# A change to a kernel

A Trainium2 kernel in raw Bass. Each change is traced through the code before it is run; then its result is given, and at the end why.

## The inputs

From the reference program:

~~~python
D_MODEL = 1024
BATCH = 1
SEQ = 128
DEPTH = 2
DEC_BATCH = 1
DEC_SEQ = 256
PAST_LEN = 128
GRID_W = 64
N_HEADS = 8
N_KV_HEADS = 4
HEAD_DIM = 64
KV_GROUP = N_HEADS // N_KV_HEADS
ROPE_THETA = 10000.0
Q_BLOCK = 128
ATTN_Q_W = N_HEADS * HEAD_DIM
ATTN_KV_W = N_KV_HEADS * HEAD_DIM
GMLP_GROUPS = 4
GMLP_CHUNK = 128
GMLP_GROUP_W = 128
GMLP_W = GMLP_GROUPS * GMLP_GROUP_W
DN_HEADS = 4
DN_DK = 128
DN_DV = 128
DN_W = DN_HEADS * DN_DV
DN_CHUNK = 64
CONV_K = 5
N_DIR = 2
N_BRANCH = 3
BRANCH_W = 512
IN_SIZES = (ATTN_Q_W, ATTN_KV_W, ATTN_KV_W, GMLP_W, GMLP_W, 3 * DN_W, N_DIR * DN_HEADS, N_DIR * DN_HEADS, DN_W, N_BRANCH * D_MODEL)
IN_W = sum(IN_SIZES)
FFN_DIM = 2816
N_EXPERTS = 8
TOP_K = 2
EXPERT_DIM = 1408
N_MOD = 6
EPS = 1e-6
kernel_name = 'hybrid_diffusion_prefix_trunk_step'
~~~

The reference program's inputs, by name, type and shape:

~~~text
x_prompt: float32 [1, 128, 1024]
x_sample: float32 [1, 256, 1024]
cache_attn_k: float32 [1, 2, 128, 4, 64]
cache_attn_v: float32 [1, 2, 128, 4, 64]
state_delta: float32 [1, 2, 2, 4, 128, 128]
c: float32 [1, 1024]
c_ctx: float32 [1024]
ada_w: float32 [2, 1024, 6144]
ada_b: float32 [2, 6144]
norms: float32 [2, 4, 1024]
w_in: float32 [2, 1024, 7184]
qk_norm: float32 [2, 2, 64]
gmlp_norm: float32 [2, 512]
gmlp_ws: float32 [2, 4, 128, 128]
gmlp_bs: float32 [2, 4, 128]
dn_conv: float32 [2, 5, 1536]
dn_a_log: float32 [2, 2, 4]
dn_dt_bias: float32 [2, 2, 4]
dn_norm: float32 [2, 128]
w_branch: float32 [2, 3, 512, 1024]
w_out: float32 [2, 1024, 1024]
ffn_w_gate: float32 [1, 1024, 2816]
ffn_w_up: float32 [1, 1024, 2816]
ffn_w_down: float32 [1, 2816, 1024]
moe_router: float32 [1, 1024, 8]
moe_w_gate: float32 [1, 8, 1024, 1408]
moe_w_up: float32 [1, 8, 1024, 1408]
moe_w_down: float32 [1, 8, 1408, 1024]
~~~

## The kernel

This version passes the check below. Parts that the changes do not touch are left out, as marked.

~~~python
import math
from contextlib import ExitStack
import numpy as np
import concourse.bass as bass
from concourse import mybir
F32 = mybir.dt.float32
F32R = mybir.dt.float32r
BF16 = mybir.dt.bfloat16
U32 = mybir.dt.uint32
I32 = mybir.dt.int32
ALU = mybir.AluOpType
ACT = mybir.ActivationFunctionType
AX = mybir.AxisListType
P = 128
D = 1024
KT = D // P
DEPTH = 2
CTX, LAT = 128, 256
TOK = CTX + LAT
# ... lines 20 to 26 left out
NE, ED = 8, 1408
EPS = 1e-6
TOP_K, SLOTS = 2, P
SIDE, REST = 64, 6
VISITS = ((0, None), (1, 0), (None, 1), (2, 2), (None, 3), (3, None))
N_SIDE = 1 + max(s for _, s in VISITS if s is not None)
N_FIX = NE - sum(item is None for item, _ in VISITS)
FIRST = 1 + max(item for item, _ in VISITS if item is not None)
MAX_ITEMS = N_FIX + REST
NI = MAX_ITEMS + 1 + N_SIDE * SIDE // SLOTS
SIDE0 = (MAX_ITEMS + 1) * SLOTS
BY_RANK = ((0, None), (1, 0), (2, 2), (3, None), (4, None), (5, None), (None, 3), (None, 1))
def expert_at(item, side):
    return item if item is not None else MAX_ITEMS + 1 + side // 2
def rank_tables():
    at = [expert_at(item, side) for item, side in BY_RANK]
    first = [SLOTS * item - 1 if item is not None else SIDE0 + SIDE * side - 1 for item, side in BY_RANK]
    room = [SLOTS * (item is not None) + SIDE * (side is not None) for item, side in BY_RANK]
    jump = [SIDE0 + SIDE * side - SLOTS - 1 - f if item is not None and side is not None else 0
            for f, (item, side) in zip(first, BY_RANK)]
    return np.array([at, first, room, jump])
# ... lines 48 to 54 left out
SEG = ((0, 0, CTX), (1, CTX, TOK))
T_QKV, T_BA, T_A, T_BT, T_UV, T_G, T_Z = 0, 12, 13, 19, 20, 26, 50
# ... lines 57 to 73 stand in the diff
ADA_DONE = {3: (1, 0), 5: (2, 1), 9: (4, 2), 11: (5, 3)}
Y_RT = 5
PER = dict(proj_mm=N_PROJ, proj_ev=N_PROJ, x_rt=6, x_dg=6, xt_p=16, h_a=8, h_d=8, h_hi=16, h_v=16,
# ... lines 77 to 87 left out
           w_up=57, p_lo=20, v_lo=37, half_mm=4)
# ... lines 89 to 125 left out
def build(nc, cst_d, x_prompt, x_sample, cache_k, cache_v, state_in, c, c_ctx, ada_w, ada_b, norms, w_in, qk_norm,
# ... lines 127 to 129 left out
    with ctx:
# ... lines 131 to 143 left out
        GT = sb_at("gates", 24 * TOK)
        CV = sb_at("conv", 12 * COUT)
        KK_ = sb("ktok", NT * 512)
        OT = sb_at("oT", 12 * TOK)
        RX = sb_at("work", 10240)
# ... lines 149 to 159 left out
        gates = v3(GT[:, :], 24)
# ... lines 161 to 197 left out
        def lane4(first):
            return [RX[:, first + 256 * x:first + 256 * (x + 1)].rearrange("p (h n) -> p h n", h=DNH) for x in range(2)]
        def dir4(first):
            return [v3(RX[:, first + 512 * d:first + 512 * (d + 1)], DNH) for d in range(2)]
        d_mq = [RX[:, 512 * x:512 * (x + 1)] for x in range(2)]
# ... lines 203 to 207 left out
        D_KWs = RX[:, 5120:6144].rearrange("p (d h n) -> p d h n", d=2, h=DNH)
        CH = slice(0, CHUNK), slice(CHUNK, P)
        def lane_bank(b, x, half=0):
            return v3(B[b + 3 * x][:, 256 * half:256 * (half + 1)], DNH)
        def kw_bank(half):
            return B[3 + 3 * half][:, :].rearrange("p (d h n) -> p d h n", d=2, h=DNH)
        def wo_upper(name):
# ... lines 215 to 222 stand in the diff
            raise ValueError(spot)
        state = RX[:, 6144:7168].rearrange("p (d h e) -> p d h e", d=2, h=DNH)
        osum = v3(OT[:, 3072:4608], NT)
        dn_rows = OT[:, 4096:4608]
# ... lines 227 to 229 left out
        sgb = v3(RX[:, 6144:6912], 2)
        ringS = upper("ring_split", "ring", 0, NSLOT * SLOT)
        hT_hi = v3(upper("hT_hi", "work", 7168, KT * TOK)[:, :], KT)
        hT_lo = v3(upper("hT_lo", "hT", 0, KT * TOK)[:, :], KT)
# ... lines 234 to 236 left out
        hid_hi = v3(upper("hid_hi", "gates", 0, FG * TOK)[:, :], FG)
        hid_lo = v3(upper("hid_lo", "conv", 0, FG * TOK)[:, :], FG)
        hidf = v3(GT[:, FG * TOK:FG * TOK + 2 * TOK], 2)
        ada_buf = RX[:, 6144:7168]
        o_hi, o_lo = v3(upper("o_hi", "work", 1536, 12 * TOK)[:, :], 12), v3(upper("o_lo", "oT", 0, 12 * TOK)[:, :], 12)
        wb_hi = [v3(upper(n, w, f, 12 * 256)[:, :], 12) for n, w, f in (("wb_hi_a", "work", 7168), ("wb_hi_b", "hT", 0))]
        merged_hi, merged_lo = (v3(upper(n, w, f, KT * TOK)[:, :], KT) for n, w, f in (("merged_hi", "gates", 0), ("merged_lo", "conv", 1536)))
# ... lines 244 to 262 left out
        xslots, yslots = (nc.dram_tensor(n, (NI * SLOTS, D), F32, kind="Internal").ap() for n in ("xslots", "yslots"))
# ... lines 264 to 271 left out
        before, item = v3(route[:, 2 * P:2 * P + NE * NE], NE), route[:, 2 * P + NE * NE:2 * P + NE * NE + NI]
# ... lines 273 to 303 left out
        def set_end(units):
            return ADA_SET[units[-1]] + 1
# ... lines 306 to 329 left out
        banks = ctx.enter_context(nc.psum_tensor("bank", [P, 8 * 512], F32))
        B = [banks[:, 512 * i:512 * (i + 1)] for i in range(8)]
# ... lines 332 to 334 left out
        S = {n: sem(n) for n in PER}
        (cst_in, mask_in, rows_in, x_in, bf_ok, rt_mm, rt_ev, side_out, sc_ok, ada_mm, ada_ev, ada_t, ada_cp, mod_ok, lw_in, cache_in, parked,
         unparked, kv_out, st_out, st_in, y_out, gu_g, gu_u, gu_s, gu_f, gu_hi, gu_h, w_hi, w_lo, down_mm, rl_mm, rl_e, ht_mm, ht_ev, route_in,
         ots_full, mw_hi, mv_lo, th_mm, hh_ok, hl_ok, ga_lo, mg_mm, msg_ok, mh_ok, ga_mm, ga_ev, dn_mm, yt_ok,
         route_ok, s_zero, zero_out, rows0, rows1, rows2, xs_in, ys_out, y_a, y_s, xo_ev, sp_turn, act_step, dve_step, pool_step) = (sem(n) for n in (
# ... lines 340 to 383 left out
        def sides_before(v):
            return sum(s is not None for _, s in VISITS[:v])
# ... lines 386 to 392 left out
        def wait(eng, name, layer, n):
            if PER[name] * layer + n > 0:
                eng.wait_ge(S[name], PER[name] * layer + n)
# ... lines 396 to 403 left out
        WIN_END = [4, 8, 12, T_A + 3, T_A + 6, T_UV + 3, T_UV + 6] + [T_G + 4 * (i + 1) for i in range(6)] + [T_Z + 3]
# ... lines 405 to 411 stand in the diff
                order += [(kind, layer, i) for i in range(first, last) for kind in (("w", "w_hi") if 7 <= i < 14 else ("w",))]
            if layer == 0:
                order += [(kind, i) for i in range(FF_GU + FF_DN) for kind in ("ff", "ff_hi")][:-1]
            order += [("ada", n) for n in at["n4"]]
        U_MOE = len(order)
        issue = list(range(U_MOE))
        for at in ADA_AT:
            u = order.index(("ada", at["wo"][0]))
# ... lines 420 to 422 left out
        WIN_END = [4, 8, 12, T_A + 3, T_A + 6, T_UV + 3, T_UV + 6] + [T_G + 4 * (i + 1) for i in range(6)] + [T_Z + 3]
# ... lines 424 to 430 left out
        def wblock(layer, i, m, split=False):
            s0 = slot(at_ring("w", layer, i)) * SLOT
            return v3((ringS if split else ring)[:, s0:s0 + SLOT], KT)[:, :, P * m:P * (m + 1)]
        def raw_unit(layer, i, split=False):
            s0 = slot(at_ring("w", layer, i)) * SLOT
            return v3((ringS if split else ring)[:, s0:s0 + (12 * 256 if i < 18 else SLOT)], 12 if i < 18 else KT)
        def upper_block(layer, i, m):
            if i < 7:
                return granules[:, m]
            s0 = slot(at_ring("w_hi", layer, i)) * SLOT
# ... lines 441 to 445 left out
        def lo_n(i, m):
            q = 4 * i + m
            return 0 if q == 0 else q - 1 if q < 4 else q if q < 16 else q - 15 if q < 28 else q - 36 if i == 13 else q - 15
        def feature_bank(n):
            return B[(n if n < T_G else n + 1) % 2]
        def token_bank(n):
            u, t = divmod(n - (T_A if n < T_BT else T_UV if n < T_G else T_Z), NT)
            return (0, 1, 4)[t] if u % 2 == 0 else (5, 6, 4)[t]
        def splits_by(pair, spot):
            late = {"uw": 26, "ws0": 27, "so0": 28, "ws1": 28}
            return late[spot] if pair == 2 and spot in late else min(24, filled(pair, spot) + 3)
        def dmas(unit):
            if unit < U_MOE and order[unit][0] in ("ff_hi", "w_hi"):
                return 0
            return 2 if unit < U_MOE and order[unit][0] == "ff" and order[unit][1] < FF_GU else 1
        def full(unit):
            return 16 * sum(dmas(u) for u in range(unit % NSLOT, unit + 1, NSLOT))
        def freed(eng, unit):
            if unit < NSLOT:
                return
            kind, *at = order[unit - NSLOT]
            if kind == "ada":
                eng.wait_ge(ada_mm, at[0] + 1)
            elif kind in ("w", "w_hi"):
# ... lines 470 to 482 left out
        def branch_done(m, b):
            first = ((0, 0), (0, 1), (1, 0), (1, 1), (0, 2), (1, 2))
# ... lines 485 to 487 left out
        FF_LOOP = 4
# ... lines 489 to 549 left out
        def parts_to(j, first=0):
# ... lines 551 to 600 left out
        def _(sp):
# ... lines 602 to 606 left out
            for u in issue:
                kind, *at = order[u]
                if u == 1:
                    sp.wait_ge(rows_in, 96)
# ... lines 611 to 627 stand in the diff
                    layer, i = divmod(at[0], ADA_U)
                    load(u, wslot(u, KT, 512), ada_w[layer, :, 512 * i:512 * (i + 1)].rearrange("(k p) n -> p k n", p=P))
                elif kind == "w":
# ... lines 631 to 640 left out
                elif kind in ("ff_hi", "w_hi"):
# ... lines 642 to 666 left out
            def store_out(i):
                for half in range(2):
                    sp.wait_ge(yt_ok, 2 * i + half + 1)
                    sp.dma_start(slot_rows(yslots, i)[:, 512 * half:512 * (half + 1)], ytok[:, 512 * half:512 * (half + 1)]).then_inc(ys_out, 16)
            def side_load(s):
                sp.dma_start(side_xs, slot_rows(xslots, MAX_ITEMS + 1 + s // 2)).then_inc(xs_in, 16)
            def rows_load(v):
                n_item, n_side = following(v)
                sp.wait_ge(ga_mm, 2 * n_item)
                sp.dma_start(xs, slot_rows(xslots, n_item)).then_inc(xs_in, 16)
# ... lines 677 to 716 left out
            with sp.Fori(FIRST, n_items) as i:
                e = sp.value_load(table[0:1, bass.ds(i, 1)], min_val=0, max_val=NE - 1)
                for j in range(M_GU + M_DN):
# ... lines 720 to 725 left out
                    if j == M_SLOT:
                        store_out(i - 1)
                        sp.wait_ge(ga_mm, 2 * i + 2)
                        sp.dma_start(xs, slot_rows(xslots, i + 1)).then_inc(xs_in, 16)
# ... lines 730 to 735 left out
        def _(pool):
# ... lines 737 to 748 left out
            pool.dma_start(RX[:, 6144:6144 + NMASK], cst_d[:, NRES:NRES + NMASK]).then_inc(mask_in, 16)
            for layer in range(DEPTH):
                wait(pool, "xk", layer, 0)
                if layer == 0:
                    first = at_ring("w", 0, 0)
                    pool.wait_ge(s_slot[slot(first)], full(first))
# ... lines 755 to 783 left out
                nc.gpsimd.memset(state, 0.0).then_inc(s_zero, 1)
                pool.wait_ge(s_zero, layer + 1)
                wait(pool, "kvt_ev", layer, 6)
                wait(pool, "beg", layer, 1)
                for pair in range(3):
# ... lines 789 to 811 left out
                    wait(pool, "d_uu", layer, 5 * pair + LAST)
# ... lines 813 to 826 left out
            pool.wait_ge(zero_out, 16 * DEPTH)
# ... lines 828 to 833 left out
            for t in range(NT):
                for j in range(TOP_K):
                    pool.indirect_dma_start(xslots, row_at(t, j), h2tok[:, t], None).then_inc(moved[t], 16)
# ... lines 837 to 839 left out
            for s in range(N_SIDE):
# ... lines 841 to 844 left out
                for x in range(2):
                    pool.dma_start(yslots[r0:r0 + SIDE, 512 * x:512 * (x + 1)], side_y[s % 2][CH[x]]).then_inc(side_out, 16)
# ... lines 847 to 853 left out
            for t in range(NT):
                for j in range(TOP_K):
                    pool.indirect_dma_start(yrow[j][:, t], None, yslots, row_at(t, j)).then_inc(moved[t], 16)
# ... lines 857 to 860 left out
        def _(pe):
# ... lines 862 to 871 left out
            def ada_quad(n, half, b):
                u, s = at_ring("ada", n), ADA_SET[n]
                c, c_last = n - ADA_SETS[s][0], len(ADA_SETS[s]) - 1
                if half == 0:
                    arrived(u)
                    if c == 0 and s:
                        pe.wait_ge(ada_cp, s)
                for j in range(ADA_G):
                    k = ADA_G * half + j
                    last = mm(B[b][ADA_M * j:ADA_M * (j + 1), :], scP[:, k, ADA_W - 2 - 2 * c:ADA_W - 2 - 2 * c + ADA_M],
                              wslot(u, KT, 512)[:, k], start=half == 0 and c == 0, stop=half == 1 and c == c_last)
                if half == 1:
                    last.then_inc(ada_mm, 1)
            def ada_turn(units, b, buf):
                w = 2 * len(units)
                pe.wait_ge(ada_ev, set_end(units))
                for m in range(4):
                    last = mm(B[b][:, w * m:w * (m + 1)], buf[:, m * P:(m + 1) * P], ada_sel[:, 0:w], start=True, stop=True)
                last.then_inc(ada_t, 1)
            def keep_warm(b, n, t=0):
                for _ in range(n):
                    mm(B[b][:, t * P:(t + 1) * P], ident, ident, start=True, stop=True)
            def ada_quads(units, b, between=()):
                for i, n in enumerate(units):
                    if i < len(between):
                        keep_warm(7, between[i])
                    for half in range(2):
                        ada_quad(n, half, b)
# ... lines 900 to 918 left out
            def bank_free(layer, n):
                wait(pe, "proj_ev", layer, n - 1)
            def feature_step(layer, n, i, m, k):
                out, hi, lo = feature_bank(n)[:, 0:TOK], upper_block(layer, i, m)[:, k], wblock(layer, i, m, True)[:, k]
                mm(out, hi, hT_hi[:, k], start=k == 0, stop=False)
                mm(out, hi, hT_lo[:, k], start=False, stop=False)
                last = mm(out, lo, hT_hi[:, k], start=False, stop=k == KT - 1)
                if k == KT - 1:
                    last.then_inc(S["proj_mm"], 1)
            def feature_tile(layer, n):
# ... lines 929 to 931 left out
                wait(pe, "p_lo" if n else "v_lo", layer, lo_n(n // 4, n % 4) + 1)
# ... lines 933 to 936 left out
            def token_tiles(layer, n, i, between=None, after=()):
                for g in range(2):
                    wait(pe, "v_lo" if 4 <= i < 7 else "p_lo", layer, lo_n(i, 2 * g + 1) + 1)
# ... lines 940 to 946 left out
                    for t in range(NT):
                        if g == 0 and T_A <= n < T_A + 3:
                            wait(pe, "proj_ev", layer, T_A)
                        elif g == 0 and n == T_Z and t == NT - 1:
                            wait(pe, "s_or", layer, 6)
                        elif g == 0 and n == T_UV and t == 0:
                            wait(pe, "proj_ev", layer, T_UV)
                        elif g == 0 and n < T_G:
                            wait(pe, "proj_ev", layer, n + t - 2 if n < T_BT else n if t == 2 else n + t - 5)
# ... lines 956 to 969 left out
            for layer in range(DEPTH):
# ... lines 971 to 973 left out
                if layer == 0:
# ... lines 975 to 981 left out
                    pe.wait_ge(ada_cp, set_end(ADA_FIRST))
# ... lines 983 to 999 left out
                def row_sums():
                    pe.wait_ge(ada_cp, set_end(at["p"]))
# ... lines 1002 to 1007 left out
                wait(pe, "proj_ev", layer, T_A + 1)
# ... lines 1009 to 1031 left out
                for i, j0 in ((0, 8), (1, 4)):
                    for t in range(NT):
                        b = 2 + 3 * i + t
                        if b == 4:
                            wait(pe, "proj_ev", layer, T_UV + 6)
                        if b == 7:
                            wait(pe, "gc_v", layer, 1)
# ... lines 1039 to 1046 stand in the diff
                    wait(pe, "kvt_ev", layer, t + 1)
                    for j in range(4):
# ... lines 1049 to 1057 left out
                    last.then_inc(S["tr_mm"], 1)
                wait(pe, "kvt_ev", layer, 6)
# ... lines 1060 to 1066 stand in the diff
                    for g in range(4):
                        last = mm(B[2 + t][:, g * P:(g + 1) * P], v3(wsT, 4)[:, g], vB[:, t, g * P:(g + 1) * P], start=True, stop=True)
# ... lines 1069 to 1074 left out
                def at_step(i):
                    t, j = divmod(i, 4)
                    return t, j // 2, j % 2, P if t == 0 else TOK
                def scores(i):
# ... lines 1079 to 1081 left out
                    for b in range(2):
                        r = slice(64 * b, 64 * b + 64)
                        keys = kTt[r, a, 0:P] if t == 0 else kTt[r, a, P:512]
# ... lines 1085 to 1092 stand in the diff
                        wait(pe, "at_n", layer, 2 * i + b + 1)
                        for kt in range(1 if i < 4 else 3):
                            last = tr(B[6 + b][:, kt * P:(kt + 1) * P], Pb[:, i % 2, b, kt * P:(kt + 1) * P])
                    last.then_inc(S["at_t"], 1)
# ... lines 1097 to 1102 stand in the diff
                    for kt, v in enumerate(vs):
                        for b in range(2):
# ... lines 1105 to 1108 left out
                wait(pe, "proj_ev", layer, T_UV + 6)
# ... lines 1110 to 1116 left out
                for i in range(2, 4 * NT + 3):
                    if i < 4 * NT:
                        scores(i)
                    if i < 4 * NT + 2:
# ... lines 1121 to 1136 stand in the diff
                    for first in range(2):
                        for h in range(DNH):
                            for d in range(2):
                                r = CH[d ^ first]
# ... lines 1141 to 1165 left out
                wait(pe, "at_o", layer, 2)
                for pair in range(3):
# ... lines 1168 to 1178 stand in the diff
                        t = TILE[pair][d]
                        for h in range(DNH):
                            last = mm(B[2 + 3 * d][:, h * P:(h + 1) * P], gg[:, t, 4 * d + h:4 * d + h + 1].to_broadcast([P, P]),
                                      inclU if d == 0 else inclL, start=True, stop=True)
                        last.then_inc(S["d_x"], 1)
                    for half, j0 in ((0, 4), (1, 0)):
                        for d in range(2):
                            for h in range(DNH):
                                for c in range(2):
                                    c0 = TCOL[TILE[pair][d]] + CHUNK * c
# ... lines 1189 to 1198 stand in the diff
                    fill(pair, "turn")
                    for s in range(1, LAST + 1):
# ... lines 1201 to 1205 left out
                        else:
                            wait(pe, "d_u", layer, 2 * LAST * pair + 2 * (s - 1))
# ... lines 1208 to 1211 left out
                        wait(pe, "d_we", layer, 2 * LAST * pair + 2 * s)
                        wait(pe, "d_t", layer, 2 * LAST * pair + 2 * s)
                        grown_u(odd).then_inc(S["d_uu"], 1)
                        if s < LAST:
                            grown_t(odd).then_inc(S["d_tt"], 1)
                        fill(pair, f"u{s}")
                    wait(pe, "d_u", layer, 2 * LAST * (pair + 1))
# ... lines 1219 to 1265 left out
                wait(pe, "proj_ev", layer, T_Z)
# ... lines 1267 to 1312 left out
                for t in range(NT):
                    if t == NT - 1:
                        pe.wait_ge(ada_cp, set_end(at["wo"]))
# ... lines 1316 to 1353 left out
                def gate_up(j, it=None):
                    first = 2 * j + (2 * FF_LOOP * it if it is not None else 0)
                    parts = [(v3(hi, KT), v3(lo, KT)) for _, hi, lo in ff_parts(j)]
                    for n in range(4):
# ... lines 1358 to 1361 left out
                        if j:
                            pe.wait_ge(used, first + r - 1)
# ... lines 1364 to 1367 left out
                if layer == 0:
                    gate_up(0)
                    pe.wait_ge(mod_ok, 4)
                    pe.wait_ge(ada_cp, set_end(at["nb"]))
# ... lines 1372 to 1401 left out
                else:
# ... lines 1403 to 1417 left out
                    for n in range(1, 2 * NT):
                        if n == 2 * NT - 1:
                            pe.wait_ge(ada_cp, set_end(at["nb"]))
# ... lines 1421 to 1602 left out
        def _(act):
# ... lines 1604 to 1609 left out
            def y_root(layer, idx, t):
                wait(act, "y_mm", layer, NT * idx + t + 1)
                link(go(junk, y_of(t), ACT.Square, accum_out=yss[:, t:t + 1]))
                go(yss[:, t:t + 1], yss[:, t:t + 1], ACT.Sqrt, bias=eps1, scale=1.0 / D).then_inc(S["y_rt"], 1)
            def y_first(layer, idx):
                act.wait_ge(*((down_mm, FF_DN) if idx else (S["wo_mm"], layer + 1)))
                link(go(junk[:, 0:512], y_of(NT - 1)[:, 0:512], ACT.Square, accum_out=yhalf))
                go(yhalf, yhalf, ACT.Identity, bias=eps1, scale=1.0 / D).then_inc(S["y_rt"], 1)
            def y_second(layer, idx):
                root = yss[:, NT - 1:NT]
                wait(act, "y_mm", layer, NT * (idx + 1))
                go(junk[:, 512:D], y_of(NT - 1)[:, 512:D], ACT.Square, accum_out=root).then_inc(S["y_rt"], 1)
                wait(act, "y_rt", layer, Y_RT * idx + NT + 1)
                go(root, root, ACT.Sqrt, bias=yhalf, scale=1.0 / D).then_inc(S["y_rt"], 1)
            def x_root(layer, idx, t):
# ... lines 1625 to 1627 left out
                go(xss[:, t:t + 1], xss[:, t:t + 1], ACT.Sqrt, bias=eps1, scale=1.0 / D).then_inc(S["x_rt"], 1)
# ... lines 1629 to 1646 left out
            def upper_w(layer, i, m):
                q = 4 * i + m
                if m == 0:
                    act.wait_ge(s_slot[slot(at_ring("w", layer, i))], full(at_ring("w", layer, i)))
                    if i >= 7:
                        freed(act, at_ring("w_hi", layer, i))
                if 4 <= q < 16:
                    wait(act, "proj_mm", layer, q - 3)
                elif 16 <= q < 28 and m < 2:
                    wait(act, "half_mm", layer, i - 3)
                elif 16 <= q < 28:
                    wait(act, "proj_mm", layer, (T_A + 3, T_A + 6, T_UV + 3)[i - 4])
                copy(upper_block(layer, i, m), wblock(layer, i, m)).then_inc(S["w_up"], 1)
            def ff_upper(j, it=None, only=slice(0, 2)):
# ... lines 1661 to 1663 left out
                for raw, hi, _ in ff_parts(j)[only]:
                    copy(hi, raw).then_inc(w_hi, 1)
            def ada_copy(units, b, buf):
                act.wait_ge(ada_mm, units[-1] + 1)
                copy(buf[:, 0:512], B[b][:, :]).then_inc(ada_ev, 1)
            for layer in range(DEPTH):
                at = ADA_AT[layer]
                def evac(n, out, func=ACT.Copy, width=512):
                    wait(act, "proj_mm", layer, n + 1)
                    src = B[token_bank(n)] if T_A <= n < T_G or n >= T_Z else feature_bank(n)
                    go(out, src[:, 0:width], func).then_inc(S["proj_ev"], 1)
# ... lines 1675 to 1682 left out
                else:
                    upper_w(layer, 0, 0)
                    h_upper(layer, 0)
                    act.wait_ge(ada_cp, set_end(ADA_AT[0]["n4"]))
# ... lines 1687 to 1691 left out
                for j in range(12):
                    wait(act, "proj_mm", layer, j + 1)
                    copy(pre[:, j, 2:2 + CTX], feature_bank(j)[:, 0:CTX])
                    copy(pre[:, j, CTX + 6:CTX + 6 + LAT], feature_bank(j)[:, CTX:TOK]).then_inc(S["proj_ev"], 1)
# ... lines 1696 to 1699 left out
                copy(baT, feature_bank(T_BA)[0:2 * BA_W, 0:TOK]).then_inc(S["proj_ev"], 1)
# ... lines 1701 to 1703 left out
                for t in range(NT):
# ... lines 1705 to 1709 left out
                    copy(dst[:, :, 1, 1], src[:, :, 2]).then_inc(S["proj_ev"], 1)
# ... lines 1711 to 1722 left out
                for t in range(NT):
                    evac(T_A + 3 + t, qkv[:, t, 512:1024])
                wait(act, "proj_mm", layer, T_BT + 1)
                copy(ba, v3(B[0][:, 0:48], NT)).then_inc(S["proj_ev"], 1)
                for m in range(2, 4):
                    upper_w(layer, 5, m)
                wait(act, "proj_ev", layer, T_BT + 1)
# ... lines 1730 to 1739 left out
                for m in range(2):
                    upper_w(layer, 6, m)
                for t in range(NT):
# ... lines 1743 to 1748 stand in the diff
                go(eg, gcs, ACT.Exp).then_inc(S["gc_e"], 1)
                wait(act, "qkn", layer, 9)
                for t in range(NT):
                    evac(T_UV + 3 + t, vB[:, t], ACT.Gelu_apprx_tanh)
                    wait(act, "proj_ev", layer, T_UV + 4 + t)
# ... lines 1754 to 1760 left out
                for i in range(6):
# ... lines 1762 to 1764 left out
                    elif i < 5:
# ... lines 1766 to 1772 stand in the diff
                    wait(act, "b_t", layer, t + 1)
# ... lines 1774 to 1777 left out
                for i in range(n_at + 4):
                    if 2 <= i < n_at + 2:
                        j = i - 2
                        w = P if j < 4 else TOK
# ... lines 1782 to 1785 left out
                    if i < n_at:
                        w = P if i < 4 else TOK
                        wait(act, "at_m", layer, i + 1)
                        for b in range(2):
                            go(Pb[:, i % 2, b, 0:w], B[2 + 2 * (i % 2) + b][:, 0:w], ACT.Exp, bias=anm[:, 2 * i + b:2 * i + b + 1],
# ... lines 1791 to 1801 stand in the diff
                        ngate[0] += 1
                    while nup[0] < splits_by(pair, spot):
                        upper_w(layer, 7 + nup[0] // 4, nup[0] % 4)
# ... lines 1805 to 1812 stand in the diff
                    for d in range(2):
                        go(D_QEG[d], v3(B[2 + 3 * d][:, :], 4), ACT.Exp).then_inc(S["d_e"], 1)
                    gates_of(pair, "in")
                    gates_of(pair, "turn")
                    wait(act, "d_tt", layer, LAST * pair + 1)
                    copy(D_T[0], lane_bank(3, 0)).then_inc(S["d_t"], 1)
                    for s in range(1, LAST + 1):
                        gates_of(pair, f"w{s}")
                        wait(act, "d_uu", layer, LAST * pair + s)
                        copy(D_U[0], lane_bank(4, 0)).then_inc(S["d_u"], 1)
                        if s < LAST:
                            wait(act, "d_tt", layer, LAST * pair + s + 1)
# ... lines 1825 to 1829 left out
                    for spot in ("uw", "ws0", "so0", "ws1"):
                        gates_of(pair, spot)
# ... lines 1832 to 1852 left out
                go(RX[:, 0:1536], OT[:, 3072:4608], ACT.Square).then_inc(S["oc_sq"], 1)
# ... lines 1854 to 1859 left out
                wait(act, "proj_ev", layer, T_Z)
# ... lines 1861 to 1898 left out
                def silu(idx, r, later):
# ... lines 1900 to 1902 left out
                    go(sgb[:, r], B[r][:, 0:TOK], ACT.Silu).then_inc(gu_s, 1)
# ... lines 1904 to 1928 left out
                else:
                    h_upper(layer, 1, False, lambda: ada_copy(at["nb"], 7, ada_buf))
                    act.wait_ge(ada_t, set_end(at["nb"]))
# ... lines 1932 to 2077 left out
            def sum_root(t):
# ... lines 2079 to 2083 left out
                go(vss[:, t:t + 1], vss[:, t:t + 1], ACT.Sqrt, bias=eps1, scale=1.0 / D).then_inc(S["y_rt"], 1)
# ... lines 2085 to 2087 left out
        def _(dve):
# ... lines 2089 to 2103 left out
            def ada_take(units, b):
                n_u = len(units)
                layer, i0 = divmod(units[0], ADA_U)
                dve.wait_ge(ada_t, set_end(units))
                dst = mod[:, layer].rearrange("p a k s -> p (a k) s")[:, 4 * i0:4 * (i0 + n_u)].rearrange("p (u m) s -> p u m s", u=n_u)
                bias = adab[:, layer, 4 * i0:4 * (i0 + n_u)].rearrange("p (u m) -> p u m", u=n_u).unsqueeze(3).to_broadcast([P, n_u, 4, 2])
                v.tensor_tensor(dst, B[b][:, 0:8 * n_u].rearrange("p (m u s) -> p u m s", m=4, u=n_u), bias, ALU.add).then_inc(ada_cp, 1)
                for i in [i0 + u for u in range(n_u) if i0 + u in ADA_DONE]:
                    dve.wait_ge(ada_cp, set_end(units))
                    a, g = ADA_DONE[i]
                    m = mod[:, layer, a]
                    if a in (1, 4):
                        link(v.tensor_scalar(m, m, 1.0, None, ALU.add))
                    v.tensor_tensor(m, m, bc(nrmT[:, layer, g], 2), ALU.mult).then_inc(mod_ok, 1)
# ... lines 2118 to 2155 left out
            for layer in range(DEPTH):
                at = ADA_AT[layer]
                def lower_block(i, m):
                    wait(dve, "w_up", layer, up_n(i, m) + 1)
                    v.tensor_tensor(wblock(layer, i, m, True), wblock(layer, i, m), upper_block(layer, i, m).bitcast(F32),
                                    ALU.subtract).then_inc(S["v_lo"], 1)
                if layer == 0:
# ... lines 2163 to 2166 left out
                    v.tensor_copy(lmask[:, :], RX[:, 6144:6144 + NMASK]).then_inc(bf_ok, 1)
# ... lines 2168 to 2176 left out
                for j in range(12):
                    wait(dve, "proj_ev", layer, j + 1)
# ... lines 2179 to 2188 left out
                def lower_gates(count):
                    while nlow[0] < count:
                        lower_block(7 + nlow[0] // 4, nlow[0] % 4)
                        nlow[0] += 1
# ... lines 2193 to 2203 left out
                wait(dve, "proj_ev", layer, T_BT + 1)
# ... lines 2205 to 2226 left out
                for t in (1, 2):
                    q5 = qkv[:, t, 0:768].rearrange("p (h a f q) -> p h a f q", h=12, a=2, f=2)
                    x1, x2 = q5[:, :, :, 0], q5[:, :, :, 1]
                    cos, sin = (rope[:, t - 1, f].unsqueeze(1).to_broadcast([P, 12, 2, HD // 4]) for f in range(2))
# ... lines 2231 to 2240 left out
                wait(dve, "gc_mm", layer, 1)
                gps = B[7][:, 0:96].rearrange("p (t n) -> p t n", t=NT)
# ... lines 2243 to 2248 stand in the diff
                    last = v.scalar_tensor_tensor(vB[:, t], vB[:, t], vss[:, t:t + 1], ggain, ALU.mult, ALU.mult)
                last.then_inc(S["v_ok"], 1)
                wait(dve, "gc_e", layer, 1)
                v.scalar_tensor_tensor(beg, beta, -1.0, eg, ALU.mult, ALU.mult).then_inc(S["beg"], 1)
                for t in range(NT):
                    wait(dve, "b_mm", layer, t + 1)
                    for g in range(4):
                        gs = slice(g * P, (g + 1) * P)
                        last = v.scalar_tensor_tensor(uB[:, t, gs], B[2 + t][:, gs], bsT[:, layer, g:g + 1], uB[:, t, gs],
# ... lines 2258 to 2264 stand in the diff
                        wait(dve, "at_s", layer, i + 1)
                        v.tensor_reduce(anm[:, 2 * i:2 * i + 2], two(2 + 2 * (i % 2), w), AX.X, ALU.max, negate=True).then_inc(S["at_m"], 1)
                    if i:
                        j = i - 1
                        w = P if j < 4 else TOK
                        for b in range(2):
                            wait(dve, "at_e", layer, 2 * j + b + 1)
# ... lines 2272 to 2278 stand in the diff
                for pair in range(3):
# ... lines 2280 to 2285 left out
                    for d in range(2):
# ... lines 2287 to 2294 stand in the diff
                        v.tensor_tensor(D_QK[x], lane_bank(3, x, 1), D_QK[x], ALU.mult)
# ... lines 2296 to 2299 left out
                    eye = eyeP.unsqueeze(1).to_broadcast([P, DNH, CHUNK])
                    wait(dve, "d_mt", layer, pair + 1)
                    for d in range(2):
                        last = v.tensor_tensor(D_U[d], lane_bank(4, d), lm[:, 0, 1 - d].unsqueeze(1).to_broadcast([P, DNH, CHUNK]), ALU.mult)
# ... lines 2304 to 2307 left out
                    lower_gates(splits_by(pair, "turn"))
                    for s in range(1, LAST + 1):
                        wait(dve, "d_w", layer, LAST * pair + s)
                        for c in range(2):
                            v.tensor_tensor(D_VT[c], lane_bank(2, c), eye, ALU.add).then_inc(S["d_we"], 1)
                        if s == 1:
                            wait(dve, "d_tt", layer, LAST * pair + 1)
                            v.tensor_copy(D_T[1], lane_bank(3, 1)).then_inc(S["d_t"], 1)
                        wait(dve, "d_uu", layer, LAST * pair + s)
                        v.tensor_copy(D_U[1], lane_bank(4, 1)).then_inc(S["d_u"], 1)
                        if s < LAST:
                            wait(dve, "d_tt", layer, LAST * pair + s + 1)
                            v.tensor_copy(D_T[1], lane_bank(3, 1)).then_inc(S["d_t"], 1)
                        lower_gates(splits_by(pair, f"w{s}"))
                    for step in range(2):
# ... lines 2323 to 2331 left out
                        if n == 0:
                            dve.wait_ge(zero_out, 16 * (layer + 1))
# ... lines 2334 to 2377 left out
                v.tensor_reduce(oss, RX[:, 0:1536].rearrange("p (n e) -> p n e", e=DK), AX.X, ALU.add).then_inc(S["oc_v"], 1)
# ... lines 2379 to 2386 left out
                for t in range(NT):
                    wait(dve, "proj_ev", layer, T_Z + t + 1)
# ... lines 2389 to 2415 left out
                def lower_parts(j, it=None, only=slice(0, 2)):
                    for g, (raw, hi, lo) in list(enumerate(ff_parts(j)))[only]:
                        dve.wait_ge(w_hi, ff_part(j, it, g))
# ... lines 2419 to 2427 left out
                def hidden(idx, r):
# ... lines 2429 to 2431 left out
                    v.tensor_tensor(hidf[:, r], B[2 + r][:, 0:TOK], sgb[:, r], ALU.mult).then_inc(gu_f, 1)
# ... lines 2433 to 2461 left out
                else:
# ... lines 2463 to 2472 left out
                    v.tensor_copy(lrow, B[6][:, 0:TOK]).then_inc(route_ok, 1)
# ... lines 2474 to 2511 left out
                    def fill_table():
# ... lines 2513 to 2522 left out
                        v.tensor_scalar(table[:, NI + 1:NI + 2], e_hi[:, NE - 1:NE], 1.0, None, ALU.subtract).then_inc(route_ok, 1)
                    def place_rows():
# ... lines 2525 to 2527 left out
                        at, first, room, jump, rest = (x.unsqueeze(1).to_broadcast([P, NT, NE])
# ... lines 2529 to 2579 left out
                    def select_last(t):
                        first, second = last_sel
# ... lines 2582 to 2700 left out
~~~

## The check

Each version is built for the chip and then run in the instruction-level simulator with its race detector on. The run must end, and the outputs must be finite and agree with the reference within bounds. A version can fail by a data race, a semaphore race, a deadlock, NaN or inf, wrong values, a read of memory that it has not written, or a refusal by the build. The simulator fills memory that was never written with NaN and refuses most reads of bytes that still belong to an earlier tile.

## Change 1, to the kernel above

~~~diff
--- before.py
+++ after.py
@@ -57,17 +57,19 @@
 N_PROJ = 53
 LEVELS = (1, 2, 4, 8, 16, 32)
 LAST = len(LEVELS) - 1
-FILL = ([("head", 8), ("in", 8), ("turn", 6)]
-        + [spot for s in range(1, LAST + 1) for spot in ((f"w{s}", 2), (f"u{s}", 4 if s < LAST else 3))]
-        + [("uw", 3), ("ws0", 3), ("so0", 4), ("ws1", 3)])
+FILL = tuple([("head", 8), ("in", 8), ("turn", 6)]
+             + [spot for s in range(1, LAST + 1) for spot in ((f"w{s}", 2), (f"u{s}", (3 if less else 4) - (s == LAST)))]
+             + [("uw", 3 - less), ("ws0", 3 - less), ("so0", 4 - less), ("ws1", 3)] for less in (1, 0, 0))
+G_EARLY = 1
+G_FIRST = [G_EARLY + sum(units for spots in FILL[:pair] for _, units in spots) // 8 for pair in range(3)]
 MASKED = -30000.0
 ADA_FIRST = (0, 1, 2, 3)
-ADA_AT = (dict(p=(4, 5, 6), d0=(7,), d1=(), oc=(8, 9), wo=(10, 11), nb=(12, 13), n4=(14, 15)),
-          dict(p=(16, 17), d0=(18,), d1=(), oc=(19, 20), wo=(21,), nb=(22, 23), n4=()))
+ADA_AT = (dict(p=(4, 5, 6), at=(7,), oc=(8, 9), wo=(10, 11), nb=(12, 13), n4=(14, 15)),
+          dict(p=(16, 17), at=(18,), oc=(19, 20), wo=(21,), nb=(22, 23), n4=()))
 P_AT = (4, 7, 10)
 ADA_U = 12
 ADA_M, ADA_G = 32, 4
-ADA_SETS = [ADA_FIRST] + [at[spot] for at in ADA_AT for spot in ("p", "d0", "d1", "oc", "wo", "nb", "n4") if at[spot]]
+ADA_SETS = [ADA_FIRST] + [at[spot] for at in ADA_AT for spot in ("p", "at", "oc", "wo", "nb", "n4") if at[spot]]
 ADA_SET = {n: i for i, units in enumerate(ADA_SETS) for n in units}
 ADA_W = 2 * max(len(units) for units in ADA_SETS)
 BA_W = 16
@@ -215,8 +217,8 @@
             i, k0, k1 = WO_K[name]
             return wo_hi[1] if name == "w18b" else wo_hi[0] if i == 18 else wo_hi[2][:, k0:k1]
         def filled(pair, spot):
-            n = 64 * pair
-            for name, units in FILL:
+            n = 8 * G_FIRST[pair]
+            for name, units in FILL[pair]:
                 n += units
                 if name == spot:
                     return n // 8
@@ -405,7 +407,7 @@
         FF_GU, FF_DN = 11, 6
         order = [("ada", n) for n in ADA_FIRST]
         for layer, at in enumerate(ADA_AT):
-            for ada, first, last in (("", 0, 2), (0, 2, 3), (1, 3, 4), (2, 4, 7), ("d0", 7, 9), ("d1", 9, 14), ("", 14, 16), ("oc", 16, 17),
+            for ada, first, last in (("", 0, 2), (0, 2, 3), (1, 3, 4), (2, 4, 7), ("at", 7, 14), ("", 14, 16), ("oc", 16, 17),
                                       ("wo0", 17, 19), ("wo1", 19, 20), ("nb", 0, 0)):
                 order += [("ada", n) for n in (at["p"][ada:ada + 1] if ada in (0, 1, 2) else at["wo"][int(ada[2]):int(ada[2]) + 1] if ada in ("wo0", "wo1")
                                          else at[ada] if ada else ())]
@@ -611,17 +613,17 @@
                 if kind == "w" and at[1] == 4:
                     wait(sp, "xt_p", at[0], KT)
                     sp.dma_start(xpark.rearrange("p (t n) -> p t n", t=NT), xt).then_inc(parked, 16)
-                if kind == "w" and at[1] == 10:
+                if kind == "w" and at[1] == 9:
+                    sp.wait_ge(s_zero, at[0] + 1)
+                    sp.dma_start((xslots, yslots)[at[0]].rearrange("(i p) n -> p i n", p=P),
+                                 RX[:, 6144:7168].unsqueeze(1).to_broadcast([P, NI, D])).then_inc(zero_out, 16)
+                if kind == "w_hi" and at[1] == 10:
                     wait(sp, "s_st", at[0], 2)
                     for d in range(2):
                         sp.dma_start(new_s[0, at[0], d].rearrange("h k e -> k h e"), state[:, d]).then_inc(st_out, 16)
                     sp.wait_ge(st_out, 32 * (at[0] + 1))
                     for d in range(2):
                         sp.dma_start(state[:, d], state_in[0, at[0], d].rearrange("h k e -> k h e")).then_inc(st_in, 16)
-                if kind == "w" and at[1] == 9:
-                    sp.wait_ge(s_zero, at[0] + 1)
-                    sp.dma_start((xslots, yslots)[at[0]].rearrange("(i p) n -> p i n", p=P),
-                                 RX[:, 6144:7168].unsqueeze(1).to_broadcast([P, NI, D])).then_inc(zero_out, 16)
                 if kind not in ("ff_hi", "w_hi"):
                     freed(sp, u)
                 if kind == "ada":
@@ -1039,8 +1041,16 @@
                         for h in range(DNH):
                             last = tr(B[b][:, h * P:(h + 1) * P], cv[:, j0 + h, TCOL[t]:TCOL[t] + P])
                         last.then_inc(S["kvt_mm"], 1)
-                if layer == 0:
-                    keep_warm(1, 5)
+                nfill = [0]
+                def gate_steps(units):
+                    for i in range(nfill[0], nfill[0] + units):
+                        n, k = divmod(i, KT)
+                        if k == 0:
+                            wait(pe, "v_lo", layer, 13 + n + 1)
+                            bank_free(layer, T_G + n)
+                        feature_step(layer, T_G + n, 7 + n // 4, n % 4, k)
+                    nfill[0] += units
+                ada_quads(at["at"], 0)
                 wait(pe, "a_ok", layer, 1)
                 pe.wait_ge(cache_in, 48 * (layer + 1))
                 for t in range(NT):
@@ -1060,7 +1070,7 @@
                 for g in range(4):
                     last = tr(B[7][:, g * P:(g + 1) * P], wsraw[:, g])
                 last.then_inc(S["tr_mm"], 1)
-                keep_warm(1, 8)
+                gate_steps(4)
                 wait(pe, "tr_ev", layer, 6)
                 wait(pe, "v_ok", layer, 1)
                 for t in range(NT):
@@ -1085,8 +1095,10 @@
                         last = mm(B[2 + 2 * (i % 2) + b][:, 0:w], qTt[r, 2 * a + x, t * P:(t + 1) * P], keys, start=True, stop=True)
                     last.then_inc(S["at_s"], 1)
                 def flip(i):
-                    if i < 5:
-                        keep_warm(1, 1 if i else 4)
+                    if i == 0:
+                        ada_turn(at["at"], 0, dn_rows)
+                    if i < 4:
+                        gate_steps(1)
                     if i:
                         wait(pe, "at_pt", layer, i)
                     for b in range(2):
@@ -1097,6 +1109,10 @@
                 def weigh(i):
                     t, a, x, w = at_step(i)
                     wait(pe, "at_pt", layer, i + 1)
+                    if i == 0:
+                        pe.wait_ge(ada_cp, set_end(at["at"]))
+                    if i == 4:
+                        wait(pe, "proj_ev", layer, T_G + G_EARLY)
                     if i == 8:
                         wait(pe, "at_o", layer, 1)
                     vs = [qkv[:, 0, 768:1024]] if t == 0 else [vcache, qkv[:, 1, 768:1024], qkv[:, 2, 768:1024]]
@@ -1121,16 +1137,8 @@
                         flip(i - 2)
                     if i >= 3:
                         weigh(i - 3)
-                nfill = [0]
                 def fill(pair, spot):
-                    units = dict(FILL)[spot]
-                    for i in range(nfill[0], nfill[0] + units):
-                        n, k = divmod(i, KT)
-                        if k == 0:
-                            wait(pe, "v_lo", layer, 13 + n + 1)
-                            bank_free(layer, T_G + n)
-                        feature_step(layer, T_G + n, 7 + n // 4, n % 4, k)
-                    nfill[0] += units
+                    gate_steps(dict(FILL[pair])[spot])
                     assert nfill[0] // 8 == filled(pair, spot)
                 QUADS = ((0, 0), (1, 1), (0, 1), (1, 0))
                 def turn_m():
@@ -1168,11 +1176,6 @@
                     fill(pair, "head")
                     if pair == 0:
                         wait(pe, "at_o", layer, 3)
-                    dn_ada = at[("d0", "d1")[pair]] if pair < 2 else ()
-                    for n in dn_ada:
-                        bank_free(layer, T_G + 8 * pair + 1)
-                        for half in range(2):
-                            ada_quad(n, half, 0)
                     if pair:
                         wait(pe, "s_or", layer, 2 * pair)
                     for d in range(2):
@@ -1189,10 +1192,6 @@
                                     last = mm(lane_bank(3, d, half)[CH[c], h], cv[:, 4 + h, c0:c0 + CHUNK], cv[:, j0 + h, c0:c0 + CHUNK],
                                               start=True, stop=True)
                     last.then_inc(S["d_x"], 1)
-                    if dn_ada:
-                        ada_turn(dn_ada, 0, dn_rows)
-                        keep_warm(7, 5)
-                        pe.wait_ge(ada_cp, set_end(dn_ada))
                     fill(pair, "in")
                     wait(pe, "d_m", layer, 2 * pair + 2)
                     turn_m().then_inc(S["d_mt"], 1)
@@ -1743,6 +1742,7 @@
                     evac(T_UV + t, uB[:, t], ACT.Gelu_apprx_tanh)
                 for m in range(2, 4):
                     upper_w(layer, 6, m)
+                upper_w(layer, 7, 0)
                 wait(act, "gc_v", layer, 1)
                 go(edec, edec, ACT.Exp)
                 go(egl, egl, ACT.Exp)
@@ -1766,7 +1766,8 @@
                         copy(kTt[:, :, 256 * (i - 3):256 * (i - 2)], v3(B[2 + i][:, :], 2)).then_inc(S["tr_ev"], 1)
                     else:
                         copy(wsT, B[7][:, :]).then_inc(S["tr_ev"], 1)
-                for m in range(3):
+                ada_copy(at["at"], 0, dn_rows)
+                for m in range(1, 3):
                     upper_w(layer, 7, m)
                 go(yhalf, one1, ACT.Exp)
                 def mixed(t):
@@ -1791,11 +1792,15 @@
                                accum_out=ars[:, 2 * i + b:2 * i + b + 1]).then_inc(S["at_e"], 1)
                     if i == 0:
                         mixed(2)
+                    if i == 5:
+                        evac(T_G, gates[:, 0], width=TOK)
                     if i >= 7 and i % 4 == 3:
                         t = i // 4 - 1
                         wait(act, "at_pv", layer, 4 * (t + 1))
                         copy(oT[:, 0, :, t * P:(t + 1) * P], v3(B[t % 2][:, :], 4)).then_inc(S["at_o"], 1)
-                ngate, nup = [0], [3]
+                upper_w(layer, 7, 3)
+                upper_w(layer, 8, 0)
+                ngate, nup = [G_EARLY], [5]
                 def gates_of(pair, spot):
                     while ngate[0] < filled(pair, spot):
                         evac(T_G + ngate[0], gates[:, ngate[0]], width=TOK)
@@ -1805,8 +1810,6 @@
                         nup[0] += 1
                 for pair in range(3):
                     gates_of(pair, "head")
-                    if pair < 2 and at[("d0", "d1")[pair]]:
-                        ada_copy(at[("d0", "d1")[pair]], 0, dn_rows)
                     for x in range(2):
                         wait(act, "d_d0", layer, 2 * pair + x + 1)
                         go(d_mq[x], d_mq[x], ACT.Exp).then_inc(S["d_e"], 1)
@@ -2243,6 +2246,7 @@
                 link(v.tensor_copy(gcs, gps[:, :, 0:8]))
                 v.tensor_tensor(edec, gps[:, :, 8:16], gcs, ALU.subtract)
                 v.tensor_copy(egl.rearrange("p t c n -> p t (c n)"), gps[:, :, 16:32]).then_inc(S["gc_v"], 1)
+                lower_gates(1)
                 wait(dve, "v_rt", layer, 1)
                 link(v.reciprocal(vss, vss))
                 for t in range(NT):
@@ -2258,7 +2262,6 @@
                                                       ALU.add, ALU.mult)
                     last.then_inc(S["b_v"], 1)
                 n_at = 4 * NT
-                lower_gates(1)
                 for i in range(n_at + 1):
                     if i < n_at:
                         w = P if i < 4 else TOK
@@ -2272,7 +2275,9 @@
                             rinv = ars[:, 2 * j + b:2 * j + b + 1]
                             link(v.reciprocal(rinv, rinv))
                             v.tensor_scalar(Pb[:, j % 2, b, 0:w], Pb[:, j % 2, b, 0:w], rinv, None, ALU.mult).then_inc(S["at_n"], 1)
-                lower_gates(3)
+                    if i == 1:
+                        ada_take(at["at"], 0)
+                lower_gates(5)
                 dve.wait_ge(kv_out, 32 * (layer + 1))
                 wait(dve, "at_o", layer, 3)
                 dve.wait_ge(bf_ok, 1)
@@ -2287,8 +2292,6 @@
                         v.tensor_tensor(D_QK[d], D_VT[d], inclB[:, d].unsqueeze(1).to_broadcast([P, DNH, CHUNK]), ALU.min)
                         v.tensor_scalar(D_M[d], D_VT[d], -1.0, 0.0, ALU.mult, ALU.min).then_inc(S["d_d0"], 1)
                     lower_gates(splits_by(pair, "head"))
-                    if pair < 2 and at[("d0", "d1")[pair]]:
-                        ada_take(at[("d0", "d1")[pair]], 0)
                     wait(dve, "d_x", layer, 3 * pair + 3)
                     for x in range(2):
                         wait(dve, "d_e", layer, 4 * pair + x + 1)
~~~

### Trace

1. The hunks in order.
 - `FILL` becomes a tuple of three lists. `G_EARLY` and `G_FIRST` are new. The `d0`/`d1` ada keys become `at`.
 - `filled` uses `G_FIRST` and `FILL[pair]`.
 - `order` merges the `d0` and `d1` entries into `("at", 7, 14)`.
 - SP: the state exchange moves from `w` 10 to `w_hi` 10, and the zeroing block is moved in the text.
 - PE: `gate_steps` replaces three `keep_warm` sites on B[1]. `ada_quads(at["at"], 0)` and `ada_turn` on B[0] move ahead into attention. `weigh` gains two waits. The ada work inside the pair loop goes.
 - ACT: `upper_w` calls for 7/0, 7/3 and 8/0 move. `ada_copy` into `dn_rows` moves. `evac(T_G, ...)` comes at i == 5. `ngate` starts at 1 and `nup` at 5.
 - DVE: `lower_gates(1)` moves earlier, 3 becomes 5, and `ada_take` comes at i == 1.

2. Fill counts. With less=1, head+in+turn is 22, the w spots give 10, the u spots give 3·4+2 = 14, and the tail is 2+2+3+3 = 10. The sum is 56. With less=0 it is 22+10+19+13 = 64. `G_FIRST` is [1, 8, 16]. The early units are `gate_steps(4)` plus one in each of flips 0 to 3, which makes 8 units, or one gate. After pair 0's head `nfill` is 16 and 16//8 = 2, while `filled(0,"head")` is (8+8)//8 = 2. Pair 0 ends at 64 and pair 2 at 192, which is 24 gates. The assert holds.

3. Ring order. In layer 0 `d1` was empty and `d0` stood before w7, exactly where `at` stands now. Layer 1 is the same with unit 18. The order of units and of `ADA_SETS` is unchanged, so `arrived` and the `ada_cp` set numbers keep their meaning.

4. SP hunk. Can the wait on `s_st` at `w_hi` 10 block w10? The unit w10 is now loaded before that wait, so the wait holds back less. The zeroing still comes before w9 is loaded. The exchange may wait for w10's slot. Pair 0 finishes gate 7 by its last fill (64 units), so with the owner two blocks back in the ring the slot is released by pair 0 itself. No cycle shows.

5. ACT and DVE early splits. Can `upper_w(layer, 7, 0)` before `gc_v` block? The matmuls of w4 and w5 are behind the `T_UV` evacuations just issued on ACT. Even w6's matmuls wait at most for `proj_ev` 23, which is already reached. DVE's `lower_gates(1)` follows `gc_v` and needs `w_up` for 7/0. ACT gives that before its own `gc_v` wait, so there is no cycle. PE's first `gate_steps` waits for `v_lo` 14 (13+0+1), which that call supplies.

6. The ada work on B[0]. Is B[0] free at `ada_quads`? The transposes before it waited for `proj_ev` T_UV+6 = 26, so n = 20 in B[0] has been evacuated. `ada_copy` waits for `ada_mm`, `ada_turn` for `ada_ev`, and `ada_take` for `ada_t`. `weigh(0)`, the next writer of B[0], waits for `ada_cp`. DVE at i == 1 waits for `ada_t`, and PE issues the turn first thing in flip(0), before any `at_n` wait. The chain closes. The other contents of OT 4096:4608 in that window lie in left-out lines.

7. Gate 0 in B[1]. `feature_bank(26)` is (26+1)%2 = 1. Its 8 steps end in flip(3). ACT evacuates at i == 5, which raises `proj_ev` to 27. `weigh(4)`, the first of t = 1 in B[1], waits for `proj_ev` T_G + 1 = 27. ACT reaches i == 5 needing `at_m` 6 and transposes up to j = 3, all issued before `weigh(4)`. This closes with neither a race nor a cycle.

8. Gate 1, the first gate inside the pair loop. Which bank does it use, and who holds it? `feature_bank(27)` is (27+1)%2 = 0, so B[0]. Attention's tile t = 2 also lands in B[0]: ACT does `copy(oT[:, 0, :, t * P:(t + 1) * P], v3(B[t % 2][:, :], 4)).then_inc(S["at_o"], 1)`, and t = 2 gives B[0] and raises `at_o` to 3. In agreement, `weigh(8)` waits for `at_o` 1 to take B[0] over from t = 0.

9. The waits in front of it. PE runs `weigh(11)`, then `wait(pe, "at_o", layer, 2)`, then `for pair in range(3):`, and directly `fill(pair, "head")`. Only after that comes `if pair == 0: wait(pe, "at_o", layer, 3)`. Before the change head's 8 units were gate 0 in B[1], for which `at_o` 2 sufficed. Now they are units 8 to 15, gate 1, in B[0].

10. Could another wait stand in for `at_o` 3? At k == 0 `gate_steps` waits for two things.
 - `bank_free(27)` is `proj_ev` 26, met long before: ACT raised it to 27 at i == 5.
 - `v_lo` 13+1+1 = 15 is the lowering of block 7/1. DVE does it at the start of `lower_gates(5)`, before DVE's own `at_o` 3 wait. Its input comes from `upper_w` 7/1, which ACT issued ahead of the attention loop. Blocks 7/3 and 8/0 do come after ACT's last copy, but they are `v_lo` 17 and 18, which gate 1 does not await.

 DVE's loop ends with `at_n` 24, which only precedes `weigh(11)`. ACT's copy of t = 2 needs `at_pv` 12 from `weigh(11)` and therefore starts after it, beside PE's next matmuls. The lines between `turn_m` and the loop are partly left out; the printed ones show function bodies and the `at_o` 2 wait.

11. The consequence. Once `weigh(11)` is done, PE's first step of gate 1 writes B[0][:, 0:384] with `start=True` while ACT's copy reads B[0][:, 0:512]. No semaphore orders the two. The Trainium skill's PSUM page calls a TensorE write and a ScalarE access to one bank and quadrant at once a collision, with wrong data for the reader. Later gates alternate banks behind the `at_o` 3 wait and `bank_free`, so they are unaffected.

12. Weighing. The ada chain, the gate 0 hand-over, the counts and the SP move close on printed lines. The open place is pair 0's head fill: B[0] is taken with `at_o` only at 2, in both layers. The missing order does not depend on timing, so the race detector should report it before any output is compared. The forecast is a race on PSUM bank 0 between PE's gate 1 matmul and ACT's copy of attention tile 2.

Verdict before the run: it fails with a data race (chance of passing: 6 in 100).

### Result

The version failed with a data race.

~~~text
PsumBankConflict: PSUM bank conflict (core 0): Activation READ(bank) and the earlier PE WRITE(bank) both use PSUM bank 0, partitions 0-31, and nothing orders them: the earlier instruction is PE instruction #1271 and engine Activation is only synchronized with PE instructions through #1268.
Prior Instruction I-2803 :  PE Matmult out=[dt.float32@bank_set:[[4096, 128], [1, 384]]] in=[dt.float32r@hT_hi_50_set:[[3072, 128], [1, 384]], dt.float32r@ring_split_49_set+12416:[[16384, 128], [1, 128]]] start_tensor_calc=False stop_tensor_calc=False tile_size=(128, 128) tile_position=(0, 0) 
Current Instruction I-12793 : ACT Activation wait:S[at_pv]>=12 out=[dt.float32@oT_set+256:[[4608, 128], [384, 4], [1, 128]]] in=[dt.float32@bank_set:[[4096, 128], [1, 512]], 0, 1, 0] func=ActivationFunctionType.Copy  update:S[at_o]++1
~~~

## Trying a fix

Steps 8 to 11 found this. PE #1271 is `feature_step`'s third matmul at k = 0: `ring_split+12416` is slot 3, m = 1, gate 1. ACT, synchronized only through #1268, reads bank 0 after `at_pv` 12. The `at_o` 3 wait must precede pair 0's head fill.

~~~diff
--- before.py
+++ after.py
@@ -1172,9 +1172,7 @@
                                 last = mm(lane_bank(3, c)[CH[d ^ (c & 1 - odd)], h], D_VT[c][r, h], D_T[c][r, h], start=True, stop=True)
                     return last
-                wait(pe, "at_o", layer, 2)
+                wait(pe, "at_o", layer, 3)
                 for pair in range(3):
                     fill(pair, "head")
-                    if pair == 0:
-                        wait(pe, "at_o", layer, 3)
                     if pair:
                         wait(pe, "s_or", layer, 2 * pair)
~~~

With `at_o` at 3, ACT has finished reading B[0] and B[1] before gate 1 starts. No cycle arises: the third copy needs only `at_pv` 12 from `weigh(11)`, already issued, and ACT copies before its 7/3 and 8/0 splits. Gate 2 in B[1] is covered too. The remaining risk is a second fault in left-out lines, such as an owner of `dn_rows`, of `gates` or of the ring slot behind the moved state exchange. Chance of passing: 80 in 100.

The patched version passed the check.

The run confirms that `at_o` 3 ahead of the head fill orders ACT's last copy before gate 1, and that no second fault lay behind it in the simulator; the patched version was not run on a chip. It cures the fault. It gives up the overlap of pair 0's head fill with that copy. The same wait could instead stand in `gate_steps` before gate 1's first step, with the same order.

## Why change 1 failed

The rule, from the Trainium skill's PSUM page and the message, is that two engines on one bank and quadrant need an order, even where their columns differ. Before the change `at_o` 2 was the right wait, since pair 0's head wrote the bank of tile 1. A chip would be harmed when the two accesses overlap: the page gives an error and wrong reads (not run). Without an overlap in time it would be harmed too if a gate 1 write landed before ACT's read, since columns 0:384 of B[0] belong to both and ACT would copy gate values as attention output.

The trace in hindsight. The forecast was right. Steps 8 to 10 decided it, and they hold.

Step 1 is false in "`gate_steps` replaces three `keep_warm` sites on B[1]": it takes two. The first site, `keep_warm(1, 5)`, gives way to the `gate_steps` definition and `ada_quads(at["at"], 0)`.

Step 6 left the other users of OT 4096:4608 to left-out lines; the patched version, which keeps the ada lines as the change wrote them, settles that for the simulator only. Step 12 therefore says too much in that the ada chain and the SP move "close on printed lines": the former leans on those left-out users, and step 4's "two blocks back" leans on `NSLOT`, whose value is left out.

To carry over. When work is moved earlier and a rotating PSUM bank index thereby shifts by one, recompute which bank each fill lands in and check that the wait ahead of it covers that bank's last reader, not the reader of the bank used before.
